# A change to a kernel

A Trainium2 kernel in raw Bass. Each change is traced through the code before it is run; then its result is given, and at the end why.

## The inputs

From the reference program:

~~~python
D_MODEL = 2048
BATCH = 1
SEQ = 256
DEPTH = 1
D_MIX = D_MODEL
D_POOL = D_MIX // 2
POOL_WINDOWS = (2, 4, 8, 16)
N_POOL_GROUPS = len(POOL_WINDOWS)
POOL_GROUP = D_POOL // N_POOL_GROUPS
D_ATTN = D_MIX - D_POOL
HEAD_DIM = 128
N_HEADS = D_ATTN // HEAD_DIM
IDX_HEADS = 16
IDX_DIM = 64
TOPK_MAX = 256
Q_BLOCK = 128
D_FF = 5632
CONV_WIDTH = 3
EPS = 1e-6
D_IN = D_POOL + 3 * D_ATTN + IDX_HEADS * IDX_DIM + IDX_DIM + IDX_HEADS
DEPTH_2 = 2
N_MIXERS = 2
N_FOX_LAYERS = (DEPTH_2 + 1) // 2
N_RET_LAYERS = DEPTH_2 // 2
FOX_HEAD_DIM = 128
FOX_HEADS = D_MODEL // FOX_HEAD_DIM
FOX_WIDTH = FOX_HEADS * FOX_HEAD_DIM
FOX_BLOCK = 128
FOX_IN_COLS = 4 * FOX_WIDTH + FOX_HEADS
RET_QK_DIM = 256
RET_HEADS = D_MODEL // RET_QK_DIM
RET_V_DIM = 2 * RET_QK_DIM
RET_QK_WIDTH = RET_HEADS * RET_QK_DIM
RET_V_WIDTH = RET_HEADS * RET_V_DIM
RET_CHUNK = 128
RET_IN_COLS = 2 * RET_QK_WIDTH + 2 * RET_V_WIDTH
ROPE_BASE = 10000.0
LN_EPS = 1e-5
GN_EPS = 1e-6
QK_EPS = 1e-6
def setup_inputs(seed=0):
    out = dict(first_inputs(seed))
    for name, value in second_inputs(seed + 1).items():
        if name != "x":
            out[name + "_2"] = value
    return out
def setup_inputs(seed=0):
    import zlib
    import numpy as np
    out = dict(_drawn_inputs(seed))
    spreads = {}
    factors = {'pool_scale': 4.675,
     'q_norm_g': 8.0,
     'k_norm_g': 8.0,
     'ffn_norm_g': 4.061,
     'conv_b': 8.0,
     'fox_b_f_2': 3.858,
     'fox_q_gain_2': 8.0,
     'fox_k_gain_2': 8.0}
    for name, (base, spread) in spreads.items():
        noise = np.random.default_rng([zlib.crc32(name.encode()), seed]).standard_normal(out[name].shape)
        drawn = base * np.exp(spread * noise) if base else spread * noise
        out[name] = jnp.asarray(drawn.astype(out[name].dtype))
    for name, factor in factors.items():
        out[name] = (out[name] * factor).astype(out[name].dtype)
    return out
~~~

## The kernel

This version passes the check below. Parts that the changes do not touch are left out, as marked.

~~~python
import numpy as np
import concourse.bass as bass
from concourse import mybir
from contextlib import ExitStack
F32 = mybir.dt.float32
F32R = mybir.dt.float32r
ALU = mybir.AluOpType
ACT = mybir.ActivationFunctionType
AX = mybir.AxisListType.X
P = 128
S = 256
TOK = S // P
D = 2048
KT = D // P
COL = 512
KC = 2
CH = KT // KC
NOUT = D // COL
# ... lines 19 to 29 left out
D_IN = 5200
# ... lines 31 to 36 stand in the diff
GROUP = 4
FOX_GROUPS = FOX_HEADS // GROUP
RET_HEADS, RET_QK, RET_V = 8, 256, 512
RET_PAIR = 2
RET_GROUPS = RET_HEADS // RET_PAIR
ALPHA = (2.0 * 2) ** 0.25
RAW = 4
SPLIT = 4
LEAD = SPLIT - 1
STRIDE, TAIL_STRIDE = 5, 2
# ... lines 47 to 53 left out
FFN_IN, FFN_OUT = 2 * CH, NOUT * 2
# ... lines 55 to 57 left out
FOX_0 = FFN_0 + PAIRS * (FFN_IN + FFN_OUT)
RET_0 = FOX_0 + 1 + FOX_GROUPS * (FOX_IN + FOX_OUT)
TOTAL = RET_0 + RET_GROUPS * (RET_IN + RET_OUT)
FFN_B = L1_BLOCKS
FOX_B = FFN_B + PAIRS * 6 + 4
RET_B = FOX_B + 1 + FOX_GROUPS * 8 + 4
class Count:
    def __init__(self, base, per=0, i=None):
        self.base, self.per, self.i = base, per, i
    def at(self, k=0, times=1):
        v = (self.base + k) * times
        return v if self.i is None else self.i * (self.per * times) + v
    def plus(self, k):
        return Count(self.base + k, self.per, self.i)
    def over(self, n):
        return Count(self.base // n, self.per // n, self.i)
    def some(self):
        return self.i is not None or self.base > 0
def constants():
    pen = np.zeros((P, 3 * P), np.float32)
# ... lines 78 to 95 left out
    return {
        "ident": np.eye(P, dtype=np.float32),
        "causal": pen,
        "poolband": np.ascontiguousarray(packed.reshape(P, -1), dtype=np.float32),
# ... lines 100 to 106 stand in the diff
    with ctx:
        def sb(name, shape, dt=F32):
            return ctx.enter_context(nc.sbuf_tensor(name, shape, dt))
        def sem(name):
            return ctx.enter_context(nc.semaphore(name))
        raw = sb("raw", [P, RAW, KC * COL])
        w_hi = sb("w_hi", [P, SPLIT, KC * COL], F32R)
        w_lo = sb("w_lo", [P, SPLIT, KC * COL], F32R)
        x_hi = sb("x_hi", [P, KT, S], F32R)
        x_lo = sb("x_lo", [P, KT, S], F32R)
        y_hi = sb("y_hi", [P, 8, S], F32R)
        y_lo = sb("y_lo", [P, 8, S], F32R)
        res = sb("res", [P, TOK, D])
        z = sb("z", [P, 6, TOK, COL])
        squares_out = z[:, 0:4, :, :].rearrange("p b t c -> p (b t c)").rearrange("p (t d) -> p t d", t=TOK)
        qk = sb("qk", [P, TOK, 8, HD])
        tmp = sb("tmp", [P, 4 * COL])
        qT = sb("qT", [P, 2, S])
        kT = sb("kT", [P, 2, S])
# ... lines 126 to 131 left out
        pen = sb("pen", [P, 3 * P])
        top8 = sb("top8", [P, 2, 8])
        w_idx = sb("w_idx", [P, TOK, IDX_HEADS])
        ident = sb("ident_sb", [P, P])
        causal = sb("causal_sb", [P, 3 * P])
        ones = sb("ones", [P, P])
        rot = sb("rot", [P, 2, TOK, P])
        cols = sb("cols", [P, 4, P])
        gains = sb("gains", [P, 80])
        small = sb("small", [P, 4])
        pconst = sb("pconst", [P, 4])
        ssq = sb("ssq", [P, 16])
        rstd = sb("rstd", [P, 16])
# ... lines 145 to 148 left out
        bfc = sb("bfc", [FOX_HEADS, 1])
# ... lines 150 to 163 stand in the diff
        band = table[:, 0:4 * 3 * P]
# ... lines 165 to 167 left out
        arena = sb("arena", [P, 6144])
        def part(at, *shape):
            n = int(np.prod(shape))
            names = "abc"[:len(shape)]
            kw = dict(zip(names, shape))
            return arena[:, at:at + n].rearrange(f"p ({' '.join(names)}) -> p {' '.join(names)}", **kw)
        qiT, poolT, pw = part(0, 8, S), part(2048, 8, S), part(4096, 8, 256)
        up = part(0, 2, 2, S + 2)
# ... lines 176 to 181 stand in the diff
        M = [ctx.enter_context(nc.psum_tensor(f"mix{b}", [P, COL], F32)) for b in range(4)]
        G_ATT, G_FFN, G_POOL, G_Q, G_K, G_FQ, G_FK, G_LG, G_LB = 0, 16, 32, 40, 41, 42, 43, 44, 60
        VECTORS = 76
        raw_full = [sem(f"raw_full{k}") for k in range(RAW)]
# ... lines 186 to 197 stand in the diff
        rel_mm, rel_sb, rel_add = sem("rel_mm"), sem("rel_sb"), sem("rel_add")
# ... lines 199 to 204 stand in the diff
        row_mm, row_add, row_mean = sem("row_mm"), sem("row_add"), sem("row_mean")
        row_var, row_eps, row_pow, row_centred = (sem("row_" + n) for n in ("var", "eps", "pow", "centred"))
        f_abs, f_exp, f_log, f_mm = (sem(n) for n in ("f_abs", "f_exp", "f_log", "f_mm"))
        want, got, added, pc = sem("power_want"), sem("power_got"), sem("power_added"), sem("power_const")
        W_RET = 4 + FOX_GROUPS + 1
        class Att:
            def __init__(self, p):
                self.normed = sem(p + "normed")
                self.gated = sem(p + "gated")
# ... lines 214 to 220 stand in the diff
                self.y_mm, self.y_hi, self.y_lo = sem(p + "y_mm"), sem(p + "y_hi"), sem(p + "y_lo")
        att, fox = Att("att_"), Att("fox_")
        r_rot, r_gated, r_tanh = sem("r_rot"), sem("r_gated"), sem("r_tanh")
        r_chain, r_rot_chain, fox_norm = sem("r_chain"), sem("r_rot_chain"), sem("fox_norm")
        dec_full, ln_full = sem("dec_full"), sem("ln_full")
# ... lines 226 to 231 left out
        w_in_v, w_out_v, w_up_v, w_down_v = tiles(w_in), tiles(w_out), tiles(w_up), tiles(w_down)
        fox_in_v, fox_out_v = tiles(fox_w_in[0]), tiles(fox_w_out[0])
# ... lines 234 to 236 left out
        def all_out(eng, blk):
            eng.wait_ge(drained[0], blk.plus(1).over(2).at())
            eng.wait_ge(drained[1], blk.over(2).at())
# ... lines 240 to 243 left out
        def _(sp):
            def chunk(g, src, kk=KC, n=COL):
                if g.base >= RAW or g.i is not None:
                    sp.wait_ge(lo_done, g.at(1 - RAW))
                slot = g.base % RAW
                sp.dma_start(raw[:, slot, 0:kk * n].rearrange("p (k c) -> p k c", k=kk), src)\
                    .then_inc(raw_full[slot], 16)
            def in_block(g, w_v, c0, n=COL, kk=KC, first=0):
                for c in range(first, KT // kk):
                    chunk(g.plus(c), w_v[:, c * kk:(c + 1) * kk, bass.ds(c0, n)], kk, n)
                return g.plus(KT // kk)
            def out_blocks(g, w_v, k0, kt):
                for n in range(NOUT):
                    for c in range(kt // KC):
                        chunk(g.plus(n * (kt // KC) + c),
                              w_v[:, bass.ds(k0 + c * KC, KC), n * COL:(n + 1) * COL])
# ... lines 260 to 272 stand in the diff
                g = in_block(g, w_in_v, c)
# ... lines 274 to 288 left out
                out_blocks(g, w_down_v, i * 4 - 4, 4)
# ... lines 290 to 296 stand in the diff
            with sp.Fori(1, FOX_GROUPS) as i:
# ... lines 298 to 323 left out
        def _(pool):
            def load(dst, src, s):
                pool.dma_start(dst, src).then_inc(s, 16)
# ... lines 327 to 345 left out
            load(band, poolband_d, c_full)
# ... lines 347 to 354 stand in the diff
            load(kiT[64:128, :], kiT[0:64, :], ki_full)
            pool.wait_ge(py_lo, 8)
            load(table[:], decay_d, dec_full)
# ... lines 358 to 369 stand in the diff
            load(gbc[:, 1, :], ln_bias[1:2, :].to_broadcast([P, D]), ln_full)
# ... lines 371 to 383 left out
        def _(pe):
            def mm(o, l, r, start, stop):
                return nc.tensor.matmul(o, l, r, start=start, stop=stop)
# ... lines 387 to 400 left out
            def in_block(g, blk, step, slot, n=COL, kk=KC, build=None, hook=True):
                par = blk.base % 2
                if blk.plus(-1).some():
                    pe.wait_ge(drained[par], blk.over(2).at())
                for c in range(KT // kk):
# ... lines 406 to 412 stand in the diff
                per = kt // KC
                nb, c = s // per, s % per
                par = (blk.base + nb) % 2
                if c == 0:
                    pe.wait_ge(drained[par], blk.plus(nb).over(2).at())
# ... lines 418 to 421 left out
                    step(slot + s)
# ... lines 423 to 432 stand in the diff
                    for t in range(TOK):
# ... lines 434 to 437 left out
            def xt_start(phase):
                for j in range(4):
                    xt(phase, j)
            def last_out(g, blk, y0, phase):
                for s in range(NOUT):
                    out_slot(g, blk, y0, 2, s)
                    if phase < 3 and s >= 2:
                        xt(phase, 2 * s - 4)
# ... lines 446 to 452 stand in the diff
                    slot = (g.base + c) % SPLIT
                    for k in range(kk):
                        wh, wl = w_hi[:, slot, k * n:k * n + P], w_lo[:, slot, k * n:k * n + P]
                        t = c * kk + k
                        mm(o, wh, x_hi[:, t, :], t == 0, False)
# ... lines 458 to 465 stand in the diff
                        pe.wait_ge(A.qk_sb, n.at())
# ... lines 467 to 471 left out
                elif what == "S":
# ... lines 473 to 486 stand in the diff
                    if h > 0:
# ... lines 488 to 491 left out
                elif what == "V":
# ... lines 493 to 500 left out
                    mm(M[3][:, P:2 * P], pT[:, 2 * P:3 * P], v[:, 1, :], False, True).then_inc(A.o_mm, 1)
                elif what == "Y":
                    pe.wait_ge(A.y_sb, n.at(1))
                    for t in range(TOK):
# ... lines 505 to 515 stand in the diff
                    if s < 8:
# ... lines 517 to 521 left out
                    step(s)
# ... lines 523 to 536 stand in the diff
            def indexer(s):
# ... lines 538 to 595 left out
            for b in range(3):
# ... lines 597 to 614 stand in the diff
                    if s in starts:
# ... lines 616 to 647 left out
            def forget(s):
                if s == 11:
                    pe.wait_ge(c_ready, 1)
                    pe.wait_ge(xt_lo, 24)
                    for t in range(TOK):
                        done = nc.tensor.transpose(M[0][:, t * 16:(t + 1) * 16], cT[:, t * P:(t + 1) * P],
# ... lines 654 to 660 stand in the diff
            def fox_group(i):
                last = i is None
                g = Count(FOX_0 + 1 + FOX_IN - per, per, i) if not last else Count(RET_0 - 2 * FOX_OUT - FOX_IN)
# ... lines 664 to 677 stand in the diff
            fox_group(None)
# ... lines 679 to 767 left out
        def _(act):
            def a_(o, i_, f, **kw):
                return nc.scalar.activation(o, i_, f, **kw)
            def split(g, k):
                g = g.plus(k)
                if g.i is None and g.base >= TOTAL:
                    return
                act.wait_ge(raw_full[g.base % RAW], g.over(RAW).at(1, 16))
                if g.plus(1 - SPLIT).some():
                    act.wait_ge(used, g.at(1 - SPLIT))
                a_(w_hi[:, g.base % SPLIT, :], raw[:, g.base % RAW, :], ACT.Copy).then_inc(hi_done, 1)
            def drain(g, blk, zb, free=(), rms=False):
                act.wait_ge(used, g.at())
                for s, v in free:
                    act.wait_ge(s, v)
                par = blk.base % 2
                for t in range(TOK):
                    done = a_(z[:, zb, t, :], acc[par][t][:], ACT.Copy, **({"scale": rs[:, t:t + 1]} if rms else {}))
# ... lines 786 to 792 stand in the diff
                        c = 2 * j + k
                        done = a_(tq[:, j % 2, k * S:(k + 1) * S], M[j % 4][:, k * S:(k + 1) * S], ACT.Identity,
                                  scale=gains[:, G_LG + c:G_LG + c + 1], bias=gains[:, G_LB + c:G_LB + c + 1])
                    done.then_inc(xt_aff, 1)
                    act.wait_ge(xt_aff, j + 1)
# ... lines 798 to 832 stand in the diff
                    step(s)
            none = lambda s: None
            def att_step(A, what, n, h, gq, gk):
# ... lines 836 to 855 left out
            def att_slots(A, n, gq, gk, y0, half, stride=STRIDE):
                def step(s):
                    for h in range(GROUP):
                        m, r = n.plus(h), s - stride * h
                        if r in (0, 2, 3):
                            att_step(A, {0: "E", 2: "P", 3: "C"}[r], m, h, gq, gk)
                        elif r == 5:
                            act.wait_ge(A.y_mm, m.at(1))
                            a_(y_hi[:, y0 + h, :], M[3][:, 0:S], ACT.Copy, scale=half).then_inc(A.y_hi, 1)
                return step
            def att_tail(g, step):
# ... lines 867 to 872 left out
# ... lines 873 to 890 stand in the diff
            act.wait_ge(used, 18)
            a_(kwT[0:NARROW, :], acc[0][0][0:NARROW, 0:S], ACT.Copy).then_inc(drained[0], 1)
# ... lines 893 to 916 left out
            drain(Count(42), Count(5), 0, [(idx_mm, 4)], rms=True)
            slots(Count(42), 8, pool_step, 8)
            drain(Count(50), Count(6), 1, rms=True)
# ... lines 920 to 928 stand in the diff
            drain(Count(82), Count(16), 0, [(att.normed, 1)], rms=True)
            slots(Count(82), 8, step, 8)
            drain(Count(90), Count(17), 1, rms=True)
# ... lines 932 to 983 left out
            g = Count(FOX_0)
# ... lines 985 to 990 stand in the diff
                    act.wait_ge(f_abs, 1)
                    a_(fT[:, 1, :], fT[:, 1, :], ACT.Exp, scale=-1.0).then_inc(f_exp, 1)
                    act.wait_ge(f_exp, 1)
                    a_(fT[:, 2, :], fT[:, 1, :], ACT.Ln, bias=1.0).then_inc(f_log, 1)
# ... lines 995 to 1079 left out
        def _(v):
            V = nc.vector
            def link(ins):
                dve_n[0] += 1
                ins.then_inc(dve, 1)
                v.wait_ge(dve, dve_n[0])
# ... lines 1086 to 1088 left out
                def link(self, ins):
                    self.k += 1
                    ins.then_inc(self.s, 1)
                    v.wait_ge(self.s, self.n.at(0, self.per) + self.k)
            def split(g, k):
                g = g.plus(k)
                if g.i is None and g.base >= TOTAL:
# ... lines 1096 to 1101 stand in the diff
                par = blk.base % 2
                v.wait_ge(used, g.at())
                v.wait_ge(drained[par], blk.over(2).at())
                v.wait_ge(drained[1 - par], blk.plus(1).over(2).at())
# ... lines 1106 to 1119 left out
            def xt_out(phase, j):
                v.wait_ge(xt_hi, 8 * phase + j + 1)
                xl = x_lo[:, 2 * j:2 * j + 2, :]
                xh = x_hi[:, 2 * j:2 * j + 2, :]
                if phase >= 2:
                    V.tensor_tensor(xl.rearrange("p k s -> p (k s)"), M[j % 4][:] if phase == 2 else tq[:, j % 2, :],
                                    xh.rearrange("p k s -> p (k s)"), ALU.subtract).then_inc(xt_lo, 1)
# ... lines 1127 to 1147 stand in the diff
                    step(s)
            def power(k, ins):
                ins.then_inc(want, 1)
                v.wait_ge(got, k.at(1))
# ... lines 1152 to 1178 left out
            def att_slots(A, n, y0, forget, head0, mask, stride=STRIDE):
# ... lines 1180 to 1191 stand in the diff
                            c = slice(t * P, (1 + 2 * t) * P)
# ... lines 1193 to 1231 left out
            def att_tail(g, blk, step, phase, after=lambda nb: None):
                for s in range(TAIL):
# ... lines 1234 to 1240 left out
                    elif HALF_AT <= s < HALF_AT + 4:
# ... lines 1242 to 1255 stand in the diff
                    done.then_inc(d_full, 1)
# ... lines 1257 to 1311 left out
            def both(one, two):
                def step(s):
                    one(s)
                    two(s)
                return step
# ... lines 1317 to 1369 left out
            out_slots(Count(FOX_0 - FFN_OUT), Count(FOX_B - 8), 2, step, 8)
# ... lines 1371 to 1377 stand in the diff
            slots(g.plus(8), 1)
# ... lines 1379 to 1386 stand in the diff
                    v.wait_ge(f_log, 1)
                    link(V.scalar_tensor_tensor(fT[:, 3, :], fT[:, 0, :], 0.0, fT[:, 2, :], ALU.min, ALU.subtract))
                    V.tensor_tensor_scan(cT, fT[:, 3, :], fT[:, 4, :], 0.0, ALU.add, ALU.add).then_inc(c_ready, 1)
                    v.wait_ge(c_ready, 1)
# ... lines 1391 to 1396 left out
            def gate(t_sem, g_sem, zb, n):
                v.wait_ge(t_sem, n)
                t = z[:, zb, :, :].rearrange("p t c -> p (t c)")
# ... lines 1400 to 1409 stand in the diff
                fox_group(i)
                out_slots(Count(FOX_0 + 1 + FOX_IN - per + 32, per, i), Count(FOX_B + 9 - 8, 8, i), 4)
            fox_group(FOX_GROUPS - 1)
            def stats_after(first):
                def after(nb):
                    block_out(v, Count(first + nb))
                    for t in range(TOK):
                        done = V.bn_stats(stats[:, t, nb, :], res[:, t, nb * COL:(nb + 1) * COL])
                    if nb == NOUT - 1:
# ... lines 1419 to 1446 stand in the diff
                    if s not in (18, 20, 22, 24):
# ... lines 1448 to 1508 left out
            def residual(s):
# ... lines 1510 to 1516 stand in the diff
                    else:
# ... lines 1518 to 1580 left out
            row_centre(1, 0)
# ... lines 1582 to 1600 stand in the diff
    args.append(nc.dram_tensor("y", (1, S, D), F32, kind="ExternalOutput").ap())
# ... lines 1602 to 1604 left out
~~~

## The check

Each version is built for the chip and then run in the instruction-level simulator with its race detector on. The run must end, and the outputs must be finite and agree with the reference within bounds. A version can fail by a data race, a semaphore race, a deadlock, NaN or inf, wrong values, a read of memory that it has not written, or a refusal by the build. The simulator fills memory that was never written with NaN and refuses most reads of bytes that still belong to an earlier tile.

## Change 1, to the kernel above

~~~diff
--- before.py
+++ after.py
@@ -31,6 +31,9 @@
 C_Q, C_K, C_V, C_QI, C_KI = 1024, 2048, 3072, 4096, 5120
 NARROW = IDX_DIM + IDX_HEADS
 NARROW_K = 8
+FORGET_PAD = 64
+FORGET_LO = 32
+X_PARTS = ((0, 2), (2, 4), (4, 8), (8, 12), (12, 16))
 D_FF = 5632
 PAIRS = D_FF // COL
 FOX_HEADS = 16
@@ -100,7 +103,7 @@
         "rotary": np.ascontiguousarray(rot.reshape(P, -1), dtype=np.float32),
         "decay": np.ascontiguousarray(dec.reshape(P, -1), dtype=np.float32),
     }
-def mixers_kernel(nc, x, w_in, pool_w, w_out, w_up, w_down, fox_w_in, fox_b_f, fox_w_out,
+def mixers_kernel(nc, x, x_cols, w_in_narrow, fox_w_forget, w_in, pool_w, w_out, w_up, w_down, fox_w_in, fox_b_f, fox_w_out,
                   ret_w_in, ret_w_out, ln_gain, ln_bias, vectors, taps,
                   ident_d, causal_d, poolband_d, rotary_d, decay_d, out):
     ctx = ExitStack()
@@ -150,14 +153,11 @@
         tq = heads[:].rearrange("p (b c) -> p b c", b=2)
         c_nat = sb("c_nat", [P, TOK * FOX_HEADS])
         cT = qT[0:FOX_HEADS, 1, :]
-        ckT = kT[0:FOX_HEADS, 1, :]
-        minus = sb("minus", [FOX_HEADS, P])
         stats = sb("stats", [P, TOK, 4, 6])
         mv = sb("mv", [P, TOK, 2])
         row_sums = sb("row_sums", [P, TOK, NOUT])
         row_stat = sb("row_stat", [P, TOK, 4])
         spare = z[:, 4:6, :, :].rearrange("p b t c -> p (b t c)")
-        rows = spare[:, 0:4 * P].rearrange("p (r c) -> p r c", r=4)
         kwT, wT, diag, rbc = (spare[:, (2 + k) * S:(3 + k) * S] for k in range(4))
         fT = spare[0:FOX_HEADS, 0:5 * S].rearrange("p (a s) -> p a s", a=5)
         table = sb("table", [P, RET_HEADS * 3 * P])
@@ -176,6 +176,9 @@
         cg, cg2, cg3 = part(1032, 2, 2, S), part(2056, 2, 2, S), part(3080, 2, 2, S)
         th, act_t, act_r = part(4104, 2, S), part(4616, 2, S), part(5128, 2, S)
         gbc = part(0, 2, D)
+        xT = part(0, KT, S)
+        decay_rows = arena[:, 0:FOX_HEADS * S]
+        c_dram = nc.dram_tensor("forget_sums", [FOX_HEADS, S], F32)
         rp = arena[:, 4096:6144]
         acc = [[ctx.enter_context(nc.psum_tensor(f"acc{b}{t}", [P, COL], F32)) for t in range(TOK)]
                for b in range(2)]
@@ -186,12 +189,13 @@
         hi_done, lo_done = sem("hi_done"), sem("lo_done")
         used = sem("used")
         drained = [sem("drained0"), sem("drained1")]
-        x_full, c_full = [sem(f"x_full{k}") for k in range(4)], sem("c_full")
+        x_full, c_full = [sem(f"x_full{k}") for k in range(len(X_PARTS))], sem("c_full")
+        rows_full = sem("rows_full")
         v_full, b_full = sem("v_full"), sem("b_full")
         xn_ready = sem("xn_ready")
         ssq_done = sem("ssq_done")
         xt_mm, xt_hi, xt_lo = sem("xt_mm"), sem("xt_hi"), sem("xt_lo")
-        vec_mm, vec_sb = sem("vec_mm"), sem("vec_sb")
+        f_copied = sem("f_copied")
         dve = sem("dve_chain")
         dve_n = [0]
         idx_mm, idx_sb = sem("idx_mm"), sem("idx_sb")
@@ -199,6 +203,7 @@
         d_full, rbc_mm, rbc_sb, ki_part, ki_full, w_full = (sem(n) for n in (
             "diag_full", "rbc_mm", "rbc_sb", "ki_part", "ki_full", "w_full"))
         xt_aff, ln_used, ln_centred, ln_scaled = (sem(n) for n in ("xt_aff", "ln_used", "ln_centred", "ln_scaled"))
+        c_stored, decay_full = sem("c_stored"), sem("decay_full")
         c_ready, out_ready = sem("c_ready"), [sem(f"out_ready{k}") for k in range(len(OUT_PARTS))]
         pd_mm, pd_sb, py_mm, py_hi, py_lo = (sem(n) for n in ("pd_mm", "pd_sb", "py_mm", "py_hi", "py_lo"))
         out_sem = sem("out_sem")
@@ -214,7 +219,7 @@
                 self.tanh = sem(p + "tanh")
                 self.masked, self.inverse = sem(p + "masked"), sem(p + "inverse")
                 self.qk_mm, self.qk_sb = sem(p + "qk_mm"), sem(p + "qk_sb")
-                self.ck = sem(p + "ck")
+                self.biased = sem(p + "biased")
                 self.s_mm, self.maxed, self.exped = sem(p + "s_mm"), sem(p + "maxed"), sem(p + "exped")
                 self.p_mm, self.p_sb = sem(p + "p_mm"), sem(p + "p_sb")
                 self.o_mm, self.y_sb = sem(p + "o_mm"), sem(p + "y_sb")
@@ -260,13 +265,23 @@
                 return g.plus(NOUT * kt // KC)
             x_v = x[0].rearrange("(t p) d -> p t d", p=P)
             g = Count(0)
-            for k in range(4):
+            xc_v = x_cols.rearrange("p (k s) -> p k s", k=KT)
+            def x_rows(k):
                 c = slice(k * COL, (k + 1) * COL)
-                sp.dma_start(res[:, :, c], x_v[:, :, c]).then_inc(x_full[k], 16)
-                chunk(g.plus(k), w_in_v[:, k * KC:(k + 1) * KC, C_QI:C_QI + COL])
-            g = in_block(g, w_in_v, C_QI, first=4)
-            g = in_block(g, w_in_v, C_QI + COL)
-            g = in_block(g, w_in_v, C_KI, NARROW, NARROW_K)
+                sp.dma_start(res[:, :, c], x_v[:, :, c]).then_inc(rows_full, 16)
+            for c in range(2 * CH):
+                if c < len(X_PARTS):
+                    a, b = X_PARTS[c]
+                    sp.dma_start(xT[:, a:b, :], xc_v[:, a:b, :]).then_inc(x_full[c], 16)
+                k = c % CH
+                chunk(g.plus(c), w_in_v[:, k * KC:(k + 1) * KC, bass.ds(C_QI + c // CH * COL, COL)])
+                if c in (5, 7, 9, 11):
+                    x_rows((c - 5) // 2)
+            g = g.plus(2 * CH)
+            for c in range(KT // NARROW_K):
+                chunk(g.plus(c), w_in_narrow.rearrange("p (k c) -> p k c", k=KT)
+                      [:, c * NARROW_K:(c + 1) * NARROW_K, :], NARROW_K, NARROW)
+            g = g.plus(KT // NARROW_K)
             g = in_block(g, w_in_v, 0)
             g = in_block(g, w_in_v, COL)
             for c in (C_Q, C_K, C_V):
@@ -290,7 +305,8 @@
             for half in range(2):
                 out_blocks(Count(FOX_0 - FFN_OUT + 4 * half), w_down_v, 4 * PAIRS - 4 + 2 * half, 2)
             g = in_block(Count(FOX_0), fox_in_v, 0)
-            g = in_block(g, fox_in_v, 4 * D, FOX_HEADS, KT)
+            chunk(g, fox_w_forget.rearrange("p (k c) -> p k c", k=KT), KT, FORGET_PAD)
+            g = g.plus(1)
             for b in range(1, 4):
                 g = in_block(g, fox_in_v, b * D)
             per = FOX_IN + FOX_OUT
@@ -347,8 +363,7 @@
             load(pw, pool_w.rearrange("g (t p) d -> p (g t) d", p=P), c_full)
             load(rot[:].rearrange("p a t c -> p (a t c)"), rotary_d, c_full)
             load(bfc[:], fox_b_f.rearrange("a h -> h a"), c_full)
-            pool.wait_ge(vec_sb, 1)
-            load(rows[0:2 * D_FF // P, :, :], taps.rearrange("a (j p) -> j a p", p=P), b_full)
+            load(cols[:, :, 0:2 * D_FF // P], taps.rearrange("p (a j) -> p a j", a=4), b_full)
             pool.wait_ge(drained[0], 2)
             load(wT[0:IDX_HEADS, :], kwT[64:64 + IDX_HEADS, :], w_full)
             pool.wait_ge(ki_part, 1)
@@ -358,12 +373,17 @@
             heads_power(Count(1))
             heads_power(Count(2))
             rows_power(3)
-            all_out(pool, Count(FOX_B))
-            load(gbc[:, 0, :], ln_gain[0:1, :].to_broadcast([P, D]), ln_full)
-            load(gbc[:, 1, :], ln_bias[0:1, :].to_broadcast([P, D]), ln_full)
+            pool.wait_ge(c_ready, 1)
+            load(c_dram.ap(), cT, c_stored)
+            pool.wait_ge(c_stored, 16)
+            load(decay_rows, c_dram.ap().rearrange("h s -> (h s)").rearrange("(o n) -> o n", o=1)
+                 .to_broadcast([P, FOX_HEADS * S]), decay_full)
             heads_power(Count(4))
             with pool.Fori(1, FOX_GROUPS) as i:
                 heads_power(Count(4, 1, i))
+            pool.wait_ge(fox.biased, FOX_HEADS)
+            load(gbc[:, 0, :], ln_gain[0:1, :].to_broadcast([P, D]), ln_full)
+            load(gbc[:, 1, :], ln_bias[0:1, :].to_broadcast([P, D]), ln_full)
             var_power(Count(W_RET - 1), LN_EPS)
             pool.wait_ge(ln_used, 1)
             load(gbc[:, 0, :], ln_gain[1:2, :].to_broadcast([P, D]), ln_full)
@@ -406,7 +426,7 @@
                     if build is not None:
                         pe.wait_ge(xt_lo, 8 * build + c + 1)
                     chunk(g.plus(c), par, x_hi, x_lo, c * kk, c == 0, c == KT // kk - 1, kk, n)
-                    if build is not None and c + 4 < 8:
+                    if build and c + 4 < 8:
                         xt(build, c + 4)
                     step(slot + c)
             def out_slot(g, blk, y0, kt, s, y=(y_hi, y_lo)):
@@ -423,10 +443,8 @@
             def xt(phase, j):
                 if j >= 4:
                     pe.wait_ge(xt_lo, 8 * phase + j - 3)
-                if phase == 0:
-                    pe.wait_ge(x_full[j // 2], 16)
-                elif phase == 3:
-                    pe.wait_ge(xn_ready, 1 + j // 2)
+                if phase == 3:
+                    pe.wait_ge(xn_ready, j + 1 if j < 2 else 2 + j // 2)
                 else:
                     block_out(pe, Count((FFN_B, FOX_B)[phase - 1] - 4 + j // 2))
                 for k in range(2):
@@ -446,7 +464,7 @@
                         xt(phase, 2 * s - 3)
             def narrow_block(g, blk, n, kk):
                 par = blk.base % 2
-                all_out(pe, blk)
+                pe.wait_ge(drained[par], blk.over(2).at())
                 o = acc[par][0][:, 0:S]
                 for c in range(KT // kk):
                     pe.wait_ge(lo_done, g.at(c + 1))
@@ -458,8 +476,19 @@
                         mm(o, wl, x_hi[:, t, :], False, False)
                         done = mm(o, wh, x_lo[:, t, :], False, t == KT - 1)
                     done.then_inc(used, 1)
+            def forget_block(g, blk):
+                par = blk.base % 2
+                pe.wait_ge(drained[par], blk.over(2).at())
+                pe.wait_ge(lo_done, g.at(1))
+                n = FORGET_LO + FOX_HEADS
+                o = acc[par][0][0:n, 0:S]
+                for k in range(KT):
+                    w = w_hi[:, g.base % SPLIT, k * FORGET_PAD:k * FORGET_PAD + n]
+                    mm(o, w, x_hi[:, k, :], k == 0, False)
+                    done = mm(o, w, x_lo[:, k, :], False, k == KT - 1)
+                done.then_inc(used, 1)
             none = lambda s: None
-            def att_step(A, what, n, h, group, forget, blk0):
+            def att_step(A, what, n, h, group, blk0):
                 if what == "T":
                     pe.wait_ge(A.normed, group.at(1))
                     if h > 0:
@@ -473,14 +502,9 @@
                     pe.wait_ge(A.qk_sb, n.at(1))
                     if h > 0:
                         pe.wait_ge(A.maxed, n.at())
-                    if forget:
-                        pe.wait_ge(A.ck, n.at(1))
                     for t in range(TOK):
                         o = M[1][:, t * P:(1 + 2 * t) * P]
-                        keys = (t + 1) * P
-                        done = mm(o, qT[:, 0, t * P:(t + 1) * P], kT[:, 0, 0:keys], True, not forget)
-                        if forget:
-                            done = mm(o, minus[:], ckT[:, 0:keys], False, True)
+                        done = mm(o, qT[:, 0, t * P:(t + 1) * P], kT[:, 0, 0:(t + 1) * P], True, True)
                     done.then_inc(A.s_mm, 1)
                 elif what == "PT":
                     pe.wait_ge(A.exped, n.at(1))
@@ -505,11 +529,11 @@
                         done = nc.tensor.transpose(M[3][:, t * P:(t + 1) * P], y_att[:, t, :], ident[:])
                     done.then_inc(A.y_mm, 1)
             ATT_AT = {0: "T", 1: "S", 3: "PT", 4: "V", 5: "Y"}
-            def att_slots(A, n, group, forget, blk0, stride=STRIDE):
+            def att_slots(A, n, group, blk0, stride=STRIDE):
                 def step(s):
                     for h in range(GROUP):
                         if s - stride * h in ATT_AT:
-                            att_step(A, ATT_AT[s - stride * h], n.plus(h), h, group, forget, blk0)
+                            att_step(A, ATT_AT[s - stride * h], n.plus(h), h, group, blk0)
                 return step
             def att_tail(g, blk, y0, step, y0_last, lo, phase):
                 for s in range(TAIL):
@@ -523,14 +547,11 @@
                 pe.wait_ge(*lo)
                 last_out(g.plus(12), blk.plus(8), y0_last + 2, phase)
             pe.wait_ge(v_full, 16 * 2)
-            nc.tensor.transpose(M[0][:, 0:76], rows[0:VECTORS, 3, :], ident[0:VECTORS, 0:VECTORS]).then_inc(vec_mm, 1)
-            pe.wait_ge(vec_sb, 1)
             def spread(s):
-                if s == 10:
+                if s == 13:
                     pe.wait_ge(d_full, 1)
                     pe.wait_ge(xt_lo, 8)
                     mm(M[0][:, 0:S], ones[:], diag, True, True).then_inc(rbc_mm, 1)
-            xt_start(0)
             in_block(Count(0), Count(0), none, 0, build=0)
             in_block(Count(8), Count(1), spread, 8)
             narrow_block(Count(16), Count(2), NARROW, NARROW_K)
@@ -597,18 +618,12 @@
                 in_block(Count(34 + 8 * b), Count(5 + b), pool_step, 8 * b)
             pe.wait_ge(py_lo, 8)
             out_blocks(Count(58), Count(8), 0, 4, none, 0)
-            pe.wait_ge(b_full, 16)
-            n = 2 * D_FF // P
-            for j in range(4):
-                done = nc.tensor.transpose(M[0][:, j * P:j * P + n], rows[0:n, j, :], ident[0:n, 0:n])
-            done.then_inc(vec_mm, 1)
             out_blocks(Count(66), Count(12), 4, 4, none, 0)
-            pe.wait_ge(vec_sb, 2)
-            step = att_slots(att, Count(0), Count(0), False, Count(8))
+            step = att_slots(att, Count(0), Count(0), Count(8))
             for b in range(3):
                 in_block(Count(74 + 8 * b), Count(16 + b), step, 8 * b)
             pe.wait_ge(att.y_lo, 4)
-            step = att_slots(att, Count(4), Count(1), False, Count(19), TAIL_STRIDE)
+            step = att_slots(att, Count(4), Count(1), Count(19), TAIL_STRIDE)
             att_tail(Count(98), Count(19), 0, step, 4, (att.y_lo, 8), 1)
             def ffn_slots(pair, blk0, starts=FFN_AT):
                 def step(s):
@@ -654,7 +669,7 @@
                                                    ident[0:FOX_HEADS, 0:FOX_HEADS])
                     done.then_inc(f_mm, 1)
             in_block(Count(FOX_0), Count(FOX_B), none, 0, build=2)
-            narrow_block(Count(FOX_0 + 8), Count(FOX_B + 1), FOX_HEADS, KT)
+            forget_block(Count(FOX_0 + 8), Count(FOX_B + 1))
             for b in range(1, 4):
                 in_block(Count(FOX_0 + 1 + 8 * b), Count(FOX_B + 1 + b), forget, 8 * b)
             per = FOX_IN + FOX_OUT
@@ -664,14 +679,14 @@
                 blk = Count(FOX_B + 5 - 8, 8, i) if not last else Count(RET_B - 16)
                 group = Count(-1, 1, i) if not last else Count(FOX_GROUPS - 2)
                 n = Count(-4, 4, i) if not last else Count(FOX_HEADS - 8)
-                step = att_slots(fox, n, group, True, blk)
+                step = att_slots(fox, n, group, blk)
                 for b in range(4):
                     in_block(g.plus(8 * b), blk.plus(b), step, 8 * b)
                 pe.wait_ge(fox.y_lo, n.at(4))
                 if not last:
                     out_blocks(g.plus(32), blk.plus(4), 0, 4, none, 0)
                     return
-                step = att_slots(fox, Count(FOX_HEADS - 4), Count(FOX_GROUPS - 1), True, blk.plus(4), TAIL_STRIDE)
+                step = att_slots(fox, Count(FOX_HEADS - 4), Count(FOX_GROUPS - 1), blk.plus(4), TAIL_STRIDE)
                 att_tail(g.plus(32), blk.plus(4), 0, step, 4, (fox.y_lo, FOX_HEADS), 3)
             with pe.Fori(1, FOX_GROUPS - 1) as i:
                 fox_group(i)
@@ -786,7 +801,7 @@
                 done.then_inc(drained[par], 1)
             def xt_out(phase, j):
                 if phase == 3:
-                    act.wait_ge(xt_mm, 24 + j + 1)
+                    act.wait_ge(xt_mm, 16 + j + 1)
                     if j >= 2:
                         act.wait_ge(xt_lo, 24 + j - 1)
                     for k in range(2):
@@ -798,35 +813,38 @@
                     a_(x_hi[:, 2 * j:2 * j + 2, :].rearrange("p k s -> p (k s)"), tq[:, j % 2, :], ACT.Copy)\
                         .then_inc(xt_hi, 1)
                     return
-                act.wait_ge(xt_mm, 8 * phase + j + 1)
+                if phase == 0:
+                    act.wait_ge(x_full[(0, 1, 2, 2, 3, 3, 4, 4)[j]], 16)
+                else:
+                    act.wait_ge(xt_mm, 8 * phase - 8 + j + 1)
                 if phase == 2:
                     a_(x_hi[:, 2 * j:2 * j + 2, :].rearrange("p k s -> p (k s)"), M[j % 4][:], ACT.Copy)\
                         .then_inc(xt_hi, 1)
                     return
                 c = (G_ATT, G_FFN)[phase] + 2 * j
                 for k in range(2):
-                    done = a_(x_hi[:, 2 * j + k, :], M[j % 4][:, k * S:(k + 1) * S], ACT.Copy,
-                              scale=gains[:, c + k:c + k + 1])
+                    src = M[j % 4][:, k * S:(k + 1) * S] if phase else xT[:, 2 * j + k, :]
+                    done = a_(x_hi[:, 2 * j + k, :], src, ACT.Copy, scale=gains[:, c + k:c + k + 1])
                 done.then_inc(xt_hi, 1)
+            def squares(phase, t):
+                if t == 0 and phase == 0:
+                    act.wait_ge(rows_full, 16 * 4)
+                elif t == 0:
+                    all_out(act, Count(FFN_B))
+                done = a_(squares_out[:, t, :], res[:, t, :], ACT.Square, accum_out=ssq[:, t:t + 1])
+                if t == TOK - 1:
+                    done.then_inc(ssq_done, 1)
             def first_block(phase, g):
                 for j in range(4):
+                    xt_out(phase, j)
                     if phase == 0 and j < LEAD:
                         split(g, j)
-                    xt_out(phase, j)
                 for s in range(CH):
                     split(g, s + LEAD)
                     if s + 4 < 8:
                         xt_out(phase, s + 4)
-                    elif phase < 2 and s < 6:
-                        t = s - 4
-                        if t == 0 and phase == 0:
-                            for k in range(4):
-                                act.wait_ge(x_full[k], 16)
-                        elif t == 0:
-                            all_out(act, Count(FFN_B))
-                        done = a_(squares_out[:, t, :], res[:, t, :], ACT.Square, accum_out=ssq[:, t:t + 1])
-                        if t == TOK - 1:
-                            done.then_inc(ssq_done, 1)
+                    elif phase == 1 and s < 6:
+                        squares(phase, s - 4)
             def slots(g, n, step, s0=0):
                 for s in range(s0, s0 + n):
                     split(g, s - s0 + LEAD)
@@ -873,18 +891,19 @@
                 slots(g.plus(12), 4, none)
             def load(dst, src):
                 act.dma_start(dst, src).then_inc(v_full, 16)
+            load(gains[:, 0:VECTORS], vectors)
             load(ident[:], ident_d)
-            load(rows[0:VECTORS, 3, :], vectors)
-            act.wait_ge(vec_mm, 1)
-            a_(gains[:, 0:VECTORS], M[0][:, 0:VECTORS], ACT.Copy).then_inc(vec_sb, 1)
-            act.wait_ge(vec_sb, 1)
+            act.wait_ge(v_full, 16 * 2)
             def spread(s):
-                if s == 11:
+                if s in (8, 9):
+                    squares(0, s - 8)
+                if s == 12:
+                    act.wait_ge(got, 1)
+                    drain(Count(8), Count(0), 0, rms=True)
+                if s == 15:
                     act.wait_ge(rbc_mm, 1)
                     a_(rbc, M[0][:, 0:S], ACT.Copy).then_inc(rbc_sb, 1)
             first_block(0, Count(0))
-            act.wait_ge(got, 1)
-            drain(Count(8), Count(0), 0, rms=True)
             slots(Count(8), 8, spread, 8)
             drain(Count(16), Count(1), 1, rms=True)
             slots(Count(16), 2, none)
@@ -920,9 +939,7 @@
             slots(Count(50), 8, pool_step, 16)
             drain(Count(58), Count(7), 2, [(pd_mm, 8)], rms=True)
             slots(Count(58), 8, none)
-            act.wait_ge(vec_mm, 2)
-            a_(cols[:].rearrange("p a c -> p (a c)"), M[0][:], ACT.Copy).then_inc(vec_sb, 1)
-            act.wait_ge(vec_sb, 2)
+            act.wait_ge(b_full, 16)
             slots(Count(66), 8, none)
             step = att_slots(att, Count(0), G_Q, G_K, 0, 1.0)
             slots(Count(74), 8, step)
@@ -985,6 +1002,10 @@
             first_block(2, g)
             drain(g.plus(8), Count(FOX_B), 0)
             def forget(s):
+                if s == 8:
+                    act.wait_ge(used, FOX_0 + 9)
+                    a_(fT[:, 3, :], acc[(FOX_B + 1) % 2][0][FORGET_LO:FORGET_LO + FOX_HEADS, 0:S], ACT.Copy)\
+                        .then_inc(f_copied, 1)
                 if s == 9:
                     block_out(act, Count(FOX_B + 1))
                     a_(fT[:, 1, :], fT[:, 0, :], ACT.Abs).then_inc(f_abs, 1)
@@ -1096,6 +1117,12 @@
                     return
                 v.wait_ge(hi_done, g.at(1))
                 a = g.base % SPLIT
+                if g.i is None and g.base == FOX_0 + 8:
+                    w = w_hi[:, a, :].rearrange("p (k c) -> p k c", c=FORGET_PAD)
+                    r = raw[:, g.base % RAW, :].rearrange("p (k c) -> p k c", c=FORGET_PAD)
+                    V.tensor_tensor(w[:, :, FORGET_LO:FORGET_LO + FOX_HEADS], r[:, :, 0:FOX_HEADS],
+                                    w[:, :, 0:FOX_HEADS], ALU.subtract).then_inc(lo_done, 1)
+                    return
                 V.tensor_tensor(w_lo[:, a, :], raw[:, g.base % RAW, :], w_hi[:, a, :], ALU.subtract)\
                     .then_inc(lo_done, 1)
             def add_out(g, blk, nb):
@@ -1127,21 +1154,24 @@
                     return
                 c = (G_ATT, G_FFN)[phase] + 2 * j
                 for k in range(2):
-                    done = V.scalar_tensor_tensor(xl[:, k, :], M[j % 4][:, k * S:(k + 1) * S],
+                    src = M[j % 4][:, k * S:(k + 1) * S] if phase else xT[:, 2 * j + k, :]
+                    done = V.scalar_tensor_tensor(xl[:, k, :], src,
                                                   gains[:, c + k:c + k + 1], xh[:, k, :], ALU.mult, ALU.subtract)
                 done.then_inc(xt_lo, 1)
             def first_block(phase, g):
                 for j in (range(4), range(2, 4), range(2, 4), ())[phase]:
+                    xt_out(phase, j)
                     if phase == 0 and j < LEAD:
                         split(g, j)
-                    xt_out(phase, j)
                 for s in range(CH):
                     split(g, s + LEAD)
                     if s + 4 < 8:
                         xt_out(phase, s + 4)
-                if phase < 2:
-                    v.wait_ge(ssq_done, phase + 1)
-                    V.tensor_scalar(ssq[:, 0:TOK], ssq[:, 0:TOK], 1.0 / D, None, ALU.mult).then_inc(want, 1)
+                if phase == 1:
+                    mean_square(phase)
+            def mean_square(phase):
+                v.wait_ge(ssq_done, phase + 1)
+                V.tensor_scalar(ssq[:, 0:TOK], ssq[:, 0:TOK], 1.0 / D, None, ALU.mult).then_inc(want, 1)
             def slots(g, n, step=lambda s: None, s0=0):
                 for s in range(s0, s0 + n):
                     split(g, s - s0 + LEAD)
@@ -1180,12 +1210,15 @@
                 def one(h, r):
                     m = n.plus(h)
                     if r == 0 and forget:
-                        if h > 0:
-                            v.wait_ge(A.s_mm, m.at())
-                        V.tensor_scalar(ckT, cT, ident[0:FOX_HEADS, bass.ds(head0 + h, 1)], None, ALU.mult)\
-                            .then_inc(A.ck, 1)
+                        for t in range(TOK):
+                            c = slice(t * P, (1 + 2 * t) * P)
+                            done = V.tensor_tensor(mask[:, c], causal[:, c],
+                                                   arena[:, bass.ds((head0 + h) * S, (t + 1) * P)], ALU.subtract)
+                        done.then_inc(A.biased, 1)
                     elif r == 1:
                         v.wait_ge(A.s_mm, m.at(1))
+                        if forget:
+                            v.wait_ge(A.biased, m.at(1))
                         if h > 0:
                             v.wait_ge(A.exped, m.at())
                         for t in range(TOK):
@@ -1242,14 +1275,15 @@
                         nb = s - HALF_AT
                         add_out(g.plus(9 + nb), blk.plus(4 + nb), nb)
                 last_out(g.plus(12), blk.plus(8), phase, after)
-            V.memset(minus[:], -1.0)
             V.memset(isc, 0.0)
             V.memset(ones[:], 1.0)
             link(V.memset(small[:], 0.0))
-            v.wait_ge(vec_sb, 1)
+            v.wait_ge(v_full, 16 * 2)
             link(V.tensor_scalar(gains[:, G_FQ:G_FQ + 1], gains[:, G_FQ:G_FQ + 1], HD ** -0.5, None, ALU.mult))
             def spread(s):
-                if s == 9:
+                if s == 10:
+                    mean_square(0)
+                if s == 12:
                     v.wait_ge(got, 1)
                     for t in range(TOK):
                         done = V.tensor_scalar(diag[:, t * P:(t + 1) * P], ident[:], rs[:, t:t + 1], None, ALU.mult)
@@ -1371,7 +1405,7 @@
             last_out(Count(FOX_0 - 4), Count(FOX_B - 4), 2)
             g = Count(FOX_0)
             first_block(2, g)
-            v.wait_ge(xt_mm, 24)
+            v.wait_ge(xt_mm, 16)
             for t in range(TOK):
                 done = V.tensor_scalar(res[:, t, :], res[:, t, :], ALPHA, None, ALU.mult)
             link(done)
@@ -1379,8 +1413,9 @@
             v.wait_ge(used, FOX_0 + 9)
             V.memset(fT[:, 4, :], 0.0)
             par = (FOX_B + 1) % 2
-            V.tensor_scalar(fT[:, 0, :], acc[par][0][0:FOX_HEADS, 0:S], bfc[:, 0:1], None, ALU.add)\
-                .then_inc(drained[par], 1)
+            v.wait_ge(f_copied, 1)
+            V.scalar_tensor_tensor(fT[:, 0, :], acc[par][0][0:FOX_HEADS, 0:S], bfc[:, 0:1], fT[:, 3, :],
+                                   ALU.add, ALU.add).then_inc(drained[par], 1)
             block_out(v, Count(FOX_B + 1))
             def forget(s):
                 if s == 10:
@@ -1400,10 +1435,11 @@
                 V.scalar_tensor_tensor(t, tmp[:, 0:TOK * COL], 1.0, t, ALU.add, ALU.mult).then_inc(g_sem, 1)
                 v.wait_ge(g_sem, n)
             gate(fox.tanh, fox.gated, 3, 1)
+            v.wait_ge(decay_full, 16)
             per = FOX_IN + FOX_OUT
             def fox_group(i):
                 g = Count(FOX_0 + 1 + FOX_IN - per, per, i)
-                slots(g, 32, both(att_slots(fox, Count(-4, 4, i), 0, True, i * 4 - 4, causal),
+                slots(g, 32, both(att_slots(fox, Count(-4, 4, i), 0, True, i * 4 - 4, pen),
                                   group_norm(Count(0, 1, i), Count(FOX_B + 6 - 8, 8, i))))
                 gate(fox.tanh, fox.gated, 3, i + 1)
             with v.Fori(1, FOX_GROUPS - 1) as i:
@@ -1419,28 +1455,28 @@
                         link(done)
                 return after
             att_tail(Count(RET_0 - 2 * FOX_OUT), Count(RET_B - 12),
-                     att_slots(fox, Count(12), 4, True, 12, causal, TAIL_STRIDE), 3, stats_after(RET_B - 4))
+                     att_slots(fox, Count(12), 4, True, 12, pen, TAIL_STRIDE), 3, stats_after(RET_B - 4))
             row_norms(W_RET - 1)
             g = Count(RET_0)
-            split(g, 0)
             v.wait_ge(got, W_RET)
-            def normalise(nb):
-                c = slice(nb * COL, (nb + 1) * COL)
+            def normalise(c0, n):
                 for t in range(TOK):
-                    done = V.tensor_scalar(res[:, t, c], res[:, t, c], mv[:, t, 0:1], rstd[:, t:t + 1],
+                    done = V.tensor_scalar(res[:, t, c0:c0 + n], res[:, t, c0:c0 + n], mv[:, t, 0:1], rstd[:, t:t + 1],
                                            ALU.subtract, ALU.mult)
                 done.then_inc(xn_ready, 1)
-            normalise(0)
-            normalise(1)
+            normalise(0, COL // 2)
+            normalise(COL // 2, COL // 2)
+            split(g, 0)
             xt_out(3, 0)
+            normalise(COL, COL)
             xt_out(3, 1)
             split(g, 1)
-            normalise(2)
+            normalise(2 * COL, COL)
             xt_out(3, 2)
             split(g, 2)
-            normalise(3)
+            normalise(3 * COL, COL)
             xt_out(3, 3)
-            v.wait_ge(xn_ready, NOUT)
+            v.wait_ge(xn_ready, NOUT + 1)
             def rotate(group, zr):
                 ch = Chain(r_rot_chain, group, 7)
                 def step(s):
@@ -1510,7 +1546,7 @@
                 if s in (8, 10, 12, 14):
                     t = (s - 8) // 4
                     if s == 8:
-                        v.wait_ge(xt_mm, 32)
+                        v.wait_ge(xt_mm, 24)
                         v.wait_ge(ln_full, 32)
                     if s % 4 == 0:
                         link(V.scalar_tensor_tensor(res[:, t, :], res[:, t, :], ALPHA, gbc[:, 0, :], ALU.mult, ALU.mult))
@@ -1582,19 +1618,31 @@
             row_centre(1, 1)
             row_scale(1, 0)
             row_scale(1, 1)
-NAMES = ["x", "w_in", "pool_w", "w_out", "w_up", "w_down", "fox_w_in_2", "fox_b_f_2", "fox_w_out_2",
+NAMES = ["w_in", "pool_w", "w_out", "w_up", "w_down", "fox_w_in_2", "fox_b_f_2", "fox_w_out_2",
          "ret_w_in_2", "ret_w_out_2", "ln_gain_2", "ln_bias_2"]
 def kernel(**inputs):
     import concourse.bacc as bacc
     from concourse.bass_utils import run_bass_kernel_spmd
     nc = bacc.Bacc("TRN2", target_bir_lowering=False, num_devices=1)
     arrays, args = {}, []
+    def columns(a):
+        return a.reshape(KT, P, -1).transpose(1, 0, 2)
+    x = np.asarray(inputs["x"])
+    arrays["in_x"] = np.ascontiguousarray(x)
+    arrays["in_x_cols"] = np.ascontiguousarray(columns(x[0].T).reshape(P, -1))
+    narrow = columns(np.asarray(inputs["w_in"])[:, C_KI:C_KI + NARROW])
+    arrays["in_w_in_narrow"] = np.ascontiguousarray(narrow.reshape(P, -1))
+    forget = columns(np.asarray(inputs["fox_w_in_2"])[0, :, 4 * D:4 * D + FOX_HEADS])
+    padded = np.zeros((P, KT, FORGET_PAD), np.float32)
+    padded[:, :, 0:FOX_HEADS] = forget
+    arrays["in_fox_w_forget"] = padded.reshape(P, -1)
     for name in NAMES:
         arrays[f"in_{name}"] = np.ascontiguousarray(inputs[name])
-    arrays["in_vectors"] = np.concatenate([np.asarray(v).reshape(-1, P) for v in (
+    arrays["in_vectors"] = np.ascontiguousarray(np.concatenate([np.asarray(v).reshape(-1, P) for v in (
         inputs["attn_norm_g"], inputs["ffn_norm_g"], inputs["pool_scale"], inputs["q_norm_g"], inputs["k_norm_g"],
-        inputs["fox_q_gain_2"], inputs["fox_k_gain_2"], inputs["ln_gain_2"][0], inputs["ln_bias_2"][0])])
-    arrays["in_taps"] = np.concatenate([np.asarray(inputs["conv_w"]), np.asarray(inputs["conv_b"])[None]])
+        inputs["fox_q_gain_2"], inputs["fox_k_gain_2"], inputs["ln_gain_2"][0], inputs["ln_bias_2"][0])]).T)
+    taps = np.concatenate([np.asarray(inputs["conv_w"]), np.asarray(inputs["conv_b"])[None]])
+    arrays["in_taps"] = np.ascontiguousarray(taps.reshape(4, -1, P).transpose(2, 0, 1).reshape(P, -1))
     arrays.update({f"const_{k}": a for k, a in constants().items()})
     for name, a in arrays.items():
         args.append(nc.dram_tensor(name, a.shape, mybir.dt.from_np(a.dtype), kind="ExternalInput").ap())
~~~

### Trace

1. Hunks in order.
   - Constants: `FORGET_PAD`, `FORGET_LO`, `X_PARTS`.
   - Signature: `x_cols`, `w_in_narrow`, `fox_w_forget`.
   - Buffers: `ckT`, `minus`, `rows` go; `xT` and `decay_rows` are arena views; `c_dram` is a DRAM tensor.
   - Semaphores: `rows_full`, `f_copied`, `c_stored`, `decay_full`, `biased`, a fifth `x_full`; `vec_mm`, `vec_sb`, `ck` go.
   - SP: x columns, late x rows, packed narrow and forget weights.
   - Pool: `cols` by DMA, decay rows through DRAM, later `gbc`.
   - PE: no phase-0 transposes, `forget_block`, no bias matmul, `xn_ready` thresholds.
   - ACT: `xt_out(0)` from `xT`, squares at 8 and 9, block 0 drained at 12, `f_copied`.
   - DVE: forget split, mask bias in `pen`, `mean_square` at 10, five `normalise` calls.
   - Host: transposed arrays and order.

2. Host layout. Arguments after `nc` are x, x_cols, w_in_narrow, fox_w_forget, then `NAMES` from `w_in`, vectors, taps and the constants. `arrays` is filled in that order. `columns(x[0].T)` gives [128,16,256], matching `xc_v`. Vectors number 16+16+8+1+1+1+1+16+16 = 76, transposed to [128,76] for `gains[:, 0:VECTORS]`. Taps become p, a, j with 88 values of j, which is what the old transposes left in `cols[:, a, 0:88]`. The layouts agree.

3. Does `xT` arrive before it is read, and is it intact? ACT waits `x_full[(0,1,2,2,3,3,4,4)[j]]`; j covers tiles 2j and 2j+1, so j=0 is part (0,2), j=3 is tiles 6,7 in (4,8), j=7 is 14,15 in (12,16). DVE waits `xt_hi`, which follows ACT's wait. `xT` fills arena 0..4095; `pw` begins at 4096. `qiT` reuses the front, but its source blocks drain only after `used` reaches 8, hence after all eight `xt_lo`. Both the fill and the reuse are ordered.

4. Can the opening stall? SP chunk c from 4 on waits `lo_done` c-3. The last x part precedes chunk 4, which needs lo_done 1; DVE gives that after `xt_out(0,0)` and split 0. ACT split 4 waits `used` 1, and PE chunk 0 needs only xt_lo 1 and lo_done 1. `if build and c + 4 < 8` skips transposes for build 0. Row loads follow chunks 5, 7, 9, 11; chunk 11 needs lo_done 8. ACT at s=8 first splits chunk 11 (used 8), then `squares` waits rows_full 64, already issued by then. No cycle appears.

5. The middle of block 1. ACT squares at 8 and 9 raise `ssq_done` to 1; DVE at 10, after split 13, waits 1 and raises `want`; Pool raises `got`. ACT at 12 (split 15, used 13) and DVE at 12 wait got 1. DVE raises d_full; PE at 13 waits it, raises `rbc_mm`; ACT at 15 (split 18, used 16) waits that. PE finishes chunk 13 before its own spread, and chunks 14, 15 need lo_done 15, 16; DVE split 15 precedes its wait at 12, and DVE is released by `got`. `narrow_block` at block 2 waits drained[0]>=1, raised by ACT at 12. It no longer waits for block 1, but that is `acc[1]`, a different bank. This closes.

6. Do the residual rows lose their ordering? DVE never waits `rows_full`. It waits `ssq_done`, which ACT raises after its own rows_full wait and after reading `res`. Later writes by `add_out` therefore follow the loads.

7. Removed transposes shift `xt_mm` by 8. Phase 1 waits 1..8, phase 2 waits 9..16, phase 3 waits 17..24. DVE's 24 became 16 and 32 became 24. `xt_lo` and `xt_hi` still count phase 0, so `xt_lo` 24 in `forget` holds.

8. `cols` readers: ACT waits b_full 16 in place of vec_sb 2; PE's wait went with its transpose. The conv lines are left out; any DVE reader follows ACT's later work through drained blocks. The `gains` load is waited by ACT and DVE at v_full 32, and DVE's `G_FQ` update touches a column phase 0 does not read.

9. Forget block. The chunk is 16×64 = 1024 floats, one slot. ACT rounds all of it, zeros included; DVE after hi_done writes raw minus hi into columns 32:48, raising lo_done once. The special branch triggers at base FOX_0+8, reached from `first_block(2)` at s=5. PE multiplies 48 columns by x_hi and x_lo: rows 0:16 hold hi, 32:48 lo. Start partition 32 is a legal quadrant. ACT copies rows 32:48 to `fT[:, 3, :]` after used FOX_0+9 and raises `f_copied`; DVE waits it before reading the bank and `fT[:, 3, :]`. DVE's sum uses one PSUM tensor and one SBUF tensor.

10. Is there a loop between that ACT step and DVE? If the first slot after the narrow chunk splits FOX_0+12, as PE's numbering suggests, it waits used FOX_0+9; SP needs lo_done FOX_0+9. DVE has split through FOX_0+11 with `slots(g.plus(8),1)` before its f_copied wait. `fT[:, 3, :]` is overwritten by DVE only after reading. No loop.

11. Decay rows. Pool waits c_ready 1, stores `cT`, waits c_stored 16, then broadcasts 16×256 floats. The DMA page of the Trainium skill says only the full completion count orders a read after a write; 16 is waited. Arena FFN data is dead: c_ready follows f_log, after ACT's and DVE's pair work and the FFN outputs. DVE waits decay_full before `fox_group`. `cT` is out of use by attention, which takes index 0 of `qT`.

12. Mask values. For t=0 columns 0:128 of `causal` minus keys 0:128; for t=1 columns 128:384 minus 256 keys from (head0+h)·256. The old matmul added −c of the same head. Heads are i·4−4+h for i=1..3, then 12+h. `biased` rises once per head, and r==1 waits m+1. The next r==0 (stride 5, or 2 in the tail) comes after r==1 on the same engine, and r==1 waits on `A.masked` after its reads of `pen`, so `pen` is not overwritten early. PE's score matmul now starts and stops itself.

13. `gbc` reuses arena 0..4095 after fox.biased 16, meaning all readers are done. Those occur in `att_tail`, before DVE asks for `var_power(W_RET - 1)`; DVE's ln_full 32 wait is later. No deadlock.

14. Phase 3: increments 1 and 2 cover 256 columns each, then 3, 4, 5 cover 512. PE waits 1, 2, 3, 3, 4, 4, 5, 5 for j=0..7, right for columns 256j. DVE's `xt_out(3,0)` needs only j=0, whose data precede it; `split(g,0)` needs only hi_done. Final wait is 5.

15. Weighing: no fault was met. The riskiest new access is the DMA of `decay_rows` over the arena and its reads into `pen`; `v.wait_ge(decay_full, 16)` and `pool.wait_ge(fox.biased, FOX_HEADS)` close its two ends. Remaining doubt lies in left-out lines and the builder's handling of the DRAM scratch. The forecast is a pass.

Verdict before the run: it passes the check (chance of passing: 82 in 100).

### Result

The version passed the check. It also gave the right result on a Trainium2 chip.

## Why change 1 passed

A near version failed with a data race:

~~~text
PsumBankConflict: PSUM bank conflict (core 0): Activation READ(mix0) and the earlier DVE READ(mix0) both use PSUM bank 4, partitions 0-31, and nothing orders them: the earlier instruction is DVE instruction #1443 and engine Activation is only synchronized with DVE instructions through #1439.
[cut]
~~~

From that version to this one:

~~~diff
--- before.py
+++ after.py
@@ -801,11 +801,4 @@
                 done.then_inc(drained[par], 1)
             def xt_out(phase, j):
-                if phase == 3 and j == 0:
-                    act.wait_ge(xt_mm, 16 + 1)
-                    for k in range(2):
-                        done = a_(x_hi[:, k, :], M[0][:, k * S:(k + 1) * S], ACT.Identity,
-                                  scale=gains[:, G_LG + k:G_LG + k + 1], bias=gains[:, G_LB + k:G_LB + k + 1])
-                    done.then_inc(xt_hi, 1)
-                    return
                 if phase == 3:
                     act.wait_ge(xt_mm, 16 + j + 1)
@@ -817,5 +810,5 @@
                                   scale=gains[:, G_LG + c:G_LG + c + 1], bias=gains[:, G_LB + c:G_LB + c + 1])
                     done.then_inc(xt_aff, 1)
-                    act.wait_ge(xt_aff, j)
+                    act.wait_ge(xt_aff, j + 1)
                     a_(x_hi[:, 2 * j:2 * j + 2, :].rearrange("p k s -> p (k s)"), tq[:, j % 2, :], ACT.Copy)\
                         .then_inc(xt_hi, 1)
@@ -1474,12 +1467,6 @@
             normalise(0, COL // 2)
             normalise(COL // 2, COL // 2)
-            v.wait_ge(xt_mm, 16 + 1)
-            for k in range(2):
-                done = V.tensor_scalar(tq[:, 0, k * S:(k + 1) * S], M[0][:, k * S:(k + 1) * S],
-                                       gains[:, G_LG + k:G_LG + k + 1], gains[:, G_LB + k:G_LB + k + 1],
-                                       ALU.mult, ALU.add)
-            link(done)
+            split(g, 0)
             xt_out(3, 0)
-            split(g, 0)
             normalise(COL, COL)
             xt_out(3, 1)
~~~

The place where the near version breaks is phase 3 of the transposes, where ACT and DVE both need each result in `M[j % 4]`. In this version ACT alone reads that bank. It waits `act.wait_ge(xt_mm, 16 + j + 1)` and writes the scaled result to `tq[:, j % 2, ...]` and then `x_hi`. DVE waits `v.wait_ge(xt_hi, 8 * phase + j + 1)` and takes its operand from `M[j % 4][:] if phase == 2 else tq[:, j % 2, :]`, so in phase 3 it reads SBUF.

The near version gave j = 0 to both engines. ACT and DVE each waited `xt_mm` for `16 + 1` and each read `M[0]`. That wait orders both behind TensorE but not one against the other.

The message names an ACT read and an earlier DVE read of mix0, bank 4, with ACT synchronized only through #1439 while the DVE read is #1443. The pair is ACT's `M[0]` activation and DVE's `V.tensor_scalar` from `M[0]`, the only DVE reads of that bank that the diff removes. The numbers fit: counting back from #1443, the two `V.tensor_scalar` reads and the second `normalise` take two instructions each, so #1439 ends the first `normalise`, whose `xn_ready` 1 TensorE waits for before j = 0.

The deciding rule comes from the message and the PSUM page of the Trainium skill: two engines in one bank and quadrant collide, reads against reads included. The page reports an error and mostly wrong data on trn2. The near version on a chip: not run. This version was also right on a chip.

The trace in hindsight. No single step decided it. The trace closed many real risks, among them the forget bank through `f_copied`, the reuse of the arena and the shifted `xt_mm` counts. It never asked which engine reads `M[0]` in phase 3, the place where the near version fails.

False: step 5, "split 15, used 13": the wait is 15 − 3 = 12. Step 5, "split 18, used 16": 18 − 3 = 15. Step 13, "Those occur in `att_tail`": of the sixteen mask builds that read the arena, heads 0 to 11 run in `fox_group`, and only heads 12 to 15 in the tail.

Steps 8 and 10 leaned on left-out lines. The pass settles the doubt over those lines and the DRAM scratch for the check; the chip run returned the right result.

To carry over. When work on a PSUM result moves from one engine to another, list every engine that reads that bank and check that a semaphore orders each pair, two reads included; a shared wait on the producing TensorE instruction does not order the readers.
